# A change to a kernel

A Trainium2 kernel in Tile. Each change is traced through the code before it is run; then its result is given, and at the end why.

## The inputs

From the reference program:

~~~python
D_MODEL = 1024
BATCH = 1
SEQ = 512
DEPTH = 1
DEC_BATCH = 8
DEC_SEQ = 16
PAST_LEN = 1024
CHUNK = 64
A_GROUPS = 4
A_GDIM = 64
A_WIDTH = A_GROUPS * A_GDIM
SGU_LEN = 128
B_HEADS = 4
B_DK = 64
B_DV = 2 * B_DK
B_WIDTH = B_HEADS * B_DV
B_QK = B_HEADS * 2 * B_DK
QBLK = 128
C_HEADS = 4
C_DK = 64
C_DV = 64
C_WIDTH = C_HEADS * C_DV
CONV_W = 4
C_QKV = C_HEADS * (2 * C_DK + C_DV)
D_MIX = A_WIDTH + B_WIDTH + C_WIDTH
P_A = 2 * A_WIDTH
P_B = 2 * B_QK + B_WIDTH
P_C = C_QKV + C_WIDTH + 2 * C_HEADS
P_IN = P_A + P_B + P_C
PEER_HEADS = 8
PEER_NKEYS = 128
PEER_N = PEER_NKEYS * PEER_NKEYS
PEER_DQ = 256
PEER_TOPK = 16
PEER_BLOCK = 512
DN_ALPHA = (2 * DEPTH) ** 0.25
DN_BETA = (8 * DEPTH) ** -0.25
LN_EPS = 1e-5
kernel_name = "hybrid_stream_encoder_step"
_first_inputs = setup_inputs
_narrow_inputs = setup_inputs
~~~

The reference program's inputs, by name, type and shape:

~~~text
x_prompt: float32 [1, 512, 1024]
x_sample: float32 [8, 16, 1024]
cache_k: float32 [1, 8, 1024, 4, 128]
cache_v: float32 [1, 8, 1024, 4, 128]
state_gdn: float32 [1, 8, 4, 64, 64]
state_conv: float32 [1, 8, 3, 768]
c_prompt: float32 [1, 1024]
c_sample: float32 [8, 1024]
w_ada: float32 [1, 1024, 6144]
b_ada: float32 [1, 6144]
w_in: float32 [1, 1024, 3080]
sgu_ln_g: float32 [1, 4, 64]
sgu_ln_b: float32 [1, 4, 64]
sgu_w: float32 [1, 4, 128, 128]
sgu_b: float32 [1, 4, 128]
lam_q1: float32 [1, 64]
lam_k1: float32 [1, 64]
lam_q2: float32 [1, 64]
lam_k2: float32 [1, 64]
diff_norm_g: float32 [1, 128]
conv_w: float32 [1, 4, 768]
gdn_a_log: float32 [1, 4]
gdn_dt_bias: float32 [1, 4]
gdn_norm_g: float32 [1, 64]
w_out: float32 [1, 1024, 1024]
ln1_g: float32 [1, 1024]
ln1_b: float32 [1, 1024]
peer_wq: float32 [1, 1024, 2048]
peer_keys: float32 [1, 8, 2, 128, 128]
expert_u: float32 [1, 16384, 1024]
expert_v: float32 [1, 16384, 1024]
ln2_g: float32 [1, 1024]
ln2_b: float32 [1, 1024]
~~~

## The kernel

This version passes the check below. Parts that the changes do not touch are left out, as marked.

~~~python
import itertools
import math
from contextlib import ExitStack
import numpy as np
import concourse.bacc as bacc
import concourse.bass as bass
import concourse.tile as tile
from concourse import mybir
from concourse.bass_utils import run_bass_kernel_spmd
F32 = mybir.dt.float32
F32R = mybir.dt.float32r
BF16 = mybir.dt.bfloat16
U32 = mybir.dt.uint32
AF = mybir.ActivationFunctionType
ALU = mybir.AluOpType
AX = mybir.AxisListType
PSUM = bass.MemoryType.PSUM
DRAM = bass.MemoryType.DRAM
P = 128
D = 1024
NT = 5
NTOK = 640
NP = 512
NB = 8
TS = 16
PAST = 1024
NK = PAST + TS
ALPHA = 2.0 ** 0.25
EPS = 1e-5
LAM0 = 0.8 - 0.6 * math.exp(-0.3 * 0)
SLOPES = [2.0 ** (-2.0 * (h + 1)) for h in range(4)]
LEVELS = [1, 2, 4, 8, 16, 32]
NEG = -1e30
_C = {}
# ... lines 35 to 37 left out
    cols, parts, at = {}, [], 0
    def put(name, a):
        nonlocal at
        a = np.ascontiguousarray(a, np.float32).reshape(P, -1)
        cols[name] = (at, at + a.shape[1])
        parts.append(a)
        at += a.shape[1]
# ... lines 45 to 49 left out
    selp = np.zeros((P, P))
    sels = np.zeros((P, P))
# ... lines 52 to 74 left out
        same = (k // c) == (i // c)
# ... lines 76 to 85 left out
CST, COLS, NC_, NM_ = _consts()
def layout(I):
    f = lambda n: np.asarray(I[n])
    c = np.ascontiguousarray
    A = {}
# ... lines 91 to 95 left out
    same = ((r // 32)[:, None] == (i // 32)[None, :]) & ((r % TS)[:, None] == (i % 32)[None, :])
# ... lines 97 to 111 left out
    A["sgub"] = np.concatenate([bs, np.tile(bs[:TS], (NB, 1))], 1)
# ... lines 113 to 127 left out
OUTS = [
# ... lines 129 to 134 left out
def lanes(*gens):
    live = [[st, i, g, sc] for i, (g, st, sc) in enumerate(gens)]
    while live:
        live.sort(key=lambda r: (r[0], r[1]))
        r = live[0]
        try:
            c = next(r[2])
            r[0] += (1.0 if c is None else c) * r[3]
        except StopIteration:
            live.pop(0)
def body(tc, I, O, stop=None, dbg=None):
# ... lines 146 to 149 left out
    def T(pool, shape, tag, dt=F32, **kw):
        uid[0] += 1
        return pool.tile(list(shape), dt, tag=tag, name=f"{tag}_{uid[0]}", **kw)
    def pool(st, name, bufs=1, side="left"):
        return st.enter_context(tc.tile_pool(name=name, bufs=bufs, side=side, reuse_waits="tile"))
    def pspool(st, name):
        return st.enter_context(tc.tile_pool(name=name, bufs=1, space=PSUM, reuse_waits="tile"))
    def dump(name, ap, sl=None):
        if name in dbg:
            nc.sync.dma_start(out=dbg[name] if sl is None else dbg[name][sl], in_=ap)
    V, S, G, PE = nc.vector, nc.scalar, nc.gpsimd, nc.tensor
    def mm(out, lhsT, rhs, start=True, stop=True, **kw):
        PE.matmul(out, lhsT=lhsT, rhs=rhs, start=start, stop=stop, **kw)
    cp = pool(es, "cp")
    wk = pool(es, "wk", bufs=2)
    dp = es.enter_context(tc.tile_pool(name="dp", bufs=1, space=DRAM))
# ... lines 166 to 168 left out
    def C(name):
        a, b = COLS[name]
        return cst[:, a:b] if a < NC_ else mask[0][:, a - NC_:b - NC_]
    ident = C("ident")
    def transpose(out, in_):
        PE.transpose(out, in_, ident)
    def rsqrt(out, v, add, tag, mul=1.0):
        n = v.shape[1]
        x = T(wk, [P, n], f"rqx{tag}")
        V.tensor_scalar(out=x, in0=v, scalar1=add, scalar2=None, op0=ALU.add)
        y = T(wk, [P, n], f"rqy{tag}", U32)
        V.tensor_scalar(out=y, in0=x.bitcast(U32), scalar1=1, scalar2=None, op0=ALU.logical_shift_right)
        V.tensor_scalar(out=y, in0=y, scalar1=-1.0, scalar2=1597463007.0, op0=ALU.mult, op1=ALU.add)
        yf = y.bitcast(F32)
        a = T(wk, [P, n], f"rqa{tag}")
        for k in range(3):
            V.tensor_tensor(out=a, in0=yf, in1=yf, op=ALU.mult)
            V.scalar_tensor_tensor(out=a, in0=a, scalar=-0.5, in1=x, op0=ALU.mult, op1=ALU.mult)
            dst = out if k == 2 and mul == 1.0 else yf
            V.scalar_tensor_tensor(out=dst, in0=a, scalar=1.5, in1=yf, op0=ALU.add, op1=ALU.mult)
        if mul != 1.0:
            V.tensor_scalar(out=out, in0=yf, scalar1=mul, scalar2=None, op0=ALU.mult)
    def ln_norm(out, x, tag):
        st = T(wk, [P, 2, 6], tag + "st")
        for h in range(2):
            V.bn_stats(out=st[:, h, :], in_=x[:, h * 512:h * 512 + 512])
        mv = T(wk, [P, 2], tag + "mv")
        V.bn_aggr(out=mv, in_=st)
        rs = T(wk, [P, 1], tag + "rs")
        rsqrt(rs, mv[:, 1:2], EPS, tag)
        V.tensor_scalar(out=out, in0=x, scalar1=mv[:, 0:1], scalar2=rs, op0=ALU.subtract, op1=ALU.mult)
    def split(raw, hi, lo, e_lo):
        S.copy(out=hi, in_=raw)
        e_lo.tensor_tensor(out=lo, in0=raw, in1=hi.bitcast(F32), op=ALU.subtract)
    (y_p, y_s, nk_p, nv_p, ng_p, ncv_p, nk_s, nv_s, ng_s, ncv_s, nsgu) = O
    nk_out = [nk_p.rearrange("a b t h d -> (a b t) (h d)"), nk_s.rearrange("a b t h d -> (a b t) (h d)")]
    nv_out = [nv_p.rearrange("a b t h d -> (a b t) (h d)"), nv_s.rearrange("a b t h d -> (a b t) (h d)")]
    def tok_out(pair, t):
        return pair[0][t * P:(t + 1) * P, :] if t < 4 else pair[1]
    rw = pool(es, "rw")
# ... lines 209 to 214 left out
    def M(n):
        m_at[0] += n
        assert m_at[0] <= D
        return misc[:, m_at[0] - n:m_at[0]]
# ... lines 219 to 222 left out
    gm = {(2, 0): gm2[:, 0:512], (2, 1): gm2[:, 512:1024], (5, 0): gm5[:, 0:512], (5, 1): gm5[:, 512:1024]}
# ... lines 224 to 237 left out
    def yc(t, a, b):
        if t == 4:
            return ycs[:, a:b]
        return ya[:, t, a:b] if b <= 256 else ycp[t][:, a - 256:b - 256]
    def vtok(t, a, b):
        return vt[:, t, a:b] if t < 4 else vts.rearrange("p h d -> p (h d)")[:, a:b]
# ... lines 244 to 249 left out
    def xbuf(shape, dt=F32):
        uid[0] += 1
        t = rg.tile([P, D], F32, tag="x", name=f"x_{uid[0]}", bufs=3)
        n = int(np.prod(shape[1:]))
        v = t[0:shape[0], 0:n]
        if len(shape) == 3:
            v = v.rearrange("p (a b) -> p a b", a=shape[1])
        return v
    RAW = 8 * 264
    def load(ap):
        t = T(rg, [P, RAW], "raw", bufs=3)
        v = t[:, 0:ap.shape[1] * ap.shape[2]].rearrange("p (a b) -> p a b", a=ap.shape[1])
        nc.sync.dma_start(out=v, in_=ap)
        return v
    def modulate(put, xn, t, wsh, wsc, banks):
        for hf in range(2):
# ... lines 266 to 284 left out
    def fbank():
        return T(pp, [P, 512], "fp", bufs=3)
# ... lines 287 to 293 left out
    def ada_mm(pm, w, r):
        for g in range(4):
            mm(pm[32 * g:32 * g + 32, :], cT[:, 4 * r + g, :], w[:, g, :], r == 0, r == 1)
# ... lines 297 to 307 left out
        S.copy(out=ms, in_=pm)
# ... lines 309 to 316 left out
        V.tensor_scalar(out=modT[:, w4, half * 4:half * 4 + 4, :], in0=src,
                        scalar1=1.0 if which in (1, 4) else 0.0, scalar2=None, op0=ALU.add)
    def tail_off(gens):
        keep = []
        for g in gens:
            try:
                next(g)
                keep.append(g)
            except StopIteration:
                pass
        gens[:] = keep
    pend = []
    def x_tile(t):
        nc.sync.dma_start(out=xns[t], in_=I["x"][t * P:(t + 1) * P, :])
        ln_norm(xns[t], xns[t], "ln")
# ... lines 332 to 350 left out
    def split_w(raw):
        hi = T(rg, [P, RAW], "whi", F32R)
        lo = T(rg, [P, RAW], "wlo", F32R)
        n = raw.shape[1] * raw.shape[2]
        v = [x[:, 0:n].rearrange("p (a b) -> p a b", a=8) for x in (hi, lo)]
        split(raw, v[0], v[1], G)
        return v
    def unit_tok(w, t, n):
        pt = T(pp, [P, 512], "mm", bufs=4)
        r = slice(t * P, (t + 1) * P)
        k = 0
        for a, b in ((hTh, w[0]), (hTl, w[0]), (hTh, w[1])):
            for dc in range(8):
                mm(pt[:, 0:n], a[:, dc, r], b[:, dc, 0:n], k == 0, k == 23)
                k += 1
        return pt
    def unit_feat(w, c0):
        b2 = [T(pp, [P, 512], "mm", bufs=4) for _ in range(2)]
        k = 0
        for a, b in ((w[0], hTh), (w[0], hTl), (w[1], hTh)):
            for dc in range(8):
                for s in range(2):
                    mm(b2[s][:, 0:320], a[:, dc, c0:c0 + P], b[:, dc, 320 * s:320 * s + 320], k == 0, k == 23)
                k += 1
        return b2
    def f_z(pt, t, c):
        S.activation(zs[:, t, :], pt[:, 0:256], AF.Silu)
        V.tensor_copy(out=ab[:, t, :], in_=pt[:, 256:264])
        return
        yield
# ... lines 381 to 384 left out
        S.copy(out=pre[:, 3:323], in_=b2[0][:, 0:320])
        S.copy(out=pre[:, 323:515], in_=b2[1][:, 0:192])
        G.tensor_copy(out=prs[:, :, 0:3], in_=sconv[:, cc])
        S.copy(out=prs[:, :, 3:3 + TS], in_=b2[1][:, 192:320].rearrange("p (b t) -> p b t", b=NB))
        G.tensor_copy(out=tails[:, cc, 0:3], in_=pre[:, NP:NP + 3])
        G.tensor_copy(out=tails[:, cc, 3:27].rearrange("p (b t) -> p b t", b=NB), in_=prs[:, :, TS:TS + 3])
        cv = xbuf([P, NTOK])
        for src, dst in ((lambda j: pre[:, j:j + NP], cv[:, 0:NP]),
                         (lambda j: prs[:, :, j:j + TS], cv[:, NP:NTOK].rearrange("p (b t) -> p b t", b=NB))):
# ... lines 394 to 401 left out
        V.tensor_copy(out=qkv[:, 0:4, cc * P:(cc + 1) * P], in_=pt.rearrange("p (t c) -> p t c", t=4))
        S.copy(out=qkv[:, 4, cc * P:(cc + 1) * P], in_=pu[:, 0:P])
    def f_u(pt, t, c):
        S.activation(yc(t, 0, 256), pt[:, 0:256], AF.Gelu_apprx_tanh)
        return
        yield
# ... lines 408 to 411 left out
        st = T(wk, [P, 4, 6], "sgst")
        mv = T(wk, [P, 4, 2], "sgmv")
        rs = T(wk, [P, 4], "sgrs")
# ... lines 415 to 421 left out
        V.tensor_tensor(out=vg, in0=vg, in1=lng, op=ALU.mult)
        V.tensor_tensor(out=vg, in0=vg, in1=lnb, op=ALU.add)
# ... lines 424 to 434 left out
    def f_k(pt, t, c):
        kt = T(rg, [P, 256], "kt", bufs=3)
        S.copy(out=kt, in_=pt[:, 0:256])
        nc.scalar.dma_start(out=tok_out(nk_out, t)[:, 256 * c:256 * c + 256], in_=kt)
        yield
        pk = fbank()
        for h in range(2):
            transpose(pk[:, h * P:(h + 1) * P], kt[:, h * P:(h + 1) * P])
        dst = kT[:, 2 * c:2 * c + 2, t * P:(t + 1) * P] if t < 4 else kTs[:, 2 * c:2 * c + 2, :]
        V.tensor_copy(out=dst, in_=pk[:, 0:256].rearrange("p (h t) -> p h t", h=2))
    def f_v(pt, t, c):
        dst = vtok(t, 256 * c, 256 * c + 256)
        S.copy(out=dst, in_=pt[:, 0:256])
        nc.scalar.dma_start(out=tok_out(nv_out, t)[:, 256 * c:256 * c + 256], in_=dst)
        return
        yield
    def f_q(b2, h):
        S.activation(qT[:, h, 0:320], b2[0][:, 0:320], AF.Copy, scale=0.125)
        V.tensor_scalar(out=qT[:, h, 320:512], in0=b2[1][:, 0:192], scalar1=0.125, scalar2=None, op0=ALU.mult)
        V.tensor_scalar(out=qTs[:, h, :], in0=b2[1][:, 192:320], scalar1=0.125, scalar2=None, op0=ALU.mult)
        return
        yield
# ... lines 457 to 461 left out
    def fetch(i):
        if i < len(jobs):
            if jobs[i] == "ada":
                loaded[i] = [load(I["wada"][na[0], r]) for r in range(2)]
                na[0] += 1
            else:
                loaded[i] = load(I["w_z"] if jobs[i][0] == "z" else I["w_a"][jobs[i][0]])
    def prep(i):
        while i < len(jobs) and jobs[i] == "ada":
            i += 1
        if i < len(jobs) and i not in ready:
            ready[i] = split_w(loaded.pop(i))
# ... lines 474 to 479 left out
    def h_tile(t):
        hm = xbuf([P, 8, P])
        modulate(hm, xns[t], t, 0, 1, fbank)
        r = slice(t * P, (t + 1) * P)
        split(hm, hTh[:, :, r], hTl[:, :, r], V)
# ... lines 485 to 489 left out
        def bc4(ap):
            return ap.unsqueeze(1).to_broadcast([P, NT, 4])
# ... lines 492 to 494 left out
        V.tensor_tensor(out=xa, in0=ab[:, :, 0:4], in1=bc4(dtb), op=ALU.add)
        V.tensor_scalar(out=xm, in0=xa, scalar1=-1.0, scalar2=None, op0=ALU.mult)
        V.tensor_tensor(out=xm, in0=xm, in1=xa, op=ALU.max)
        S.activation(xe, xm, AF.Exp, scale=-1.0)
        V.tensor_scalar(out=xm, in0=xe, scalar1=2.0, scalar2=None, op0=ALU.add)
        V.reciprocal(out=xm, in_=xm)
        V.tensor_tensor(out=xe, in0=xe, in1=xm, op=ALU.mult)
        V.tensor_tensor(out=xm, in0=xe, in1=xe, op=ALU.mult)
        pol = T(wk, [P, NT, 4], "pol", bufs=1)
        V.tensor_scalar(out=pol, in0=xm, scalar1=1.0 / 17.0, scalar2=None, op0=ALU.mult)
        for q in (15, 13, 11, 9, 7, 5, 3):
            V.scalar_tensor_tensor(out=pol, in0=pol, scalar=1.0 / q, in1=xm, op0=ALU.add, op1=ALU.mult)
        V.scalar_tensor_tensor(out=pol, in0=pol, scalar=1.0, in1=xe, op0=ALU.add, op1=ALU.mult)
        V.tensor_scalar(out=xa, in0=xa, scalar1=0.0, scalar2=None, op0=ALU.max)
        V.scalar_tensor_tensor(out=xa, in0=pol, scalar=2.0, in1=xa, op0=ALU.mult, op1=ALU.add)
        ea = T(wk, [P, 4], "ea", bufs=1)
        S.activation(ea, alog, AF.Exp)
        V.tensor_scalar(out=ea, in0=ea, scalar1=-1.0, scalar2=None, op0=ALU.mult)
        V.tensor_tensor(out=g_all, in0=xa, in1=bc4(ea), op=ALU.mult)
        S.activation(beta, ab[:, :, 4:8], AF.Exp, scale=-1.0)
        V.tensor_scalar(out=beta, in0=beta, scalar1=1.0, scalar2=None, op0=ALU.add)
        V.reciprocal(out=beta, in_=beta)
        lq = T(wk, [P, 2, 64], "lq", bufs=1)
        V.tensor_tensor(out=lq, in0=small[:, 512:640].rearrange("p (a d) -> p a d", a=2),
                        in1=small[:, 640:768].rearrange("p (a d) -> p a d", a=2), op=ALU.mult)
        l2 = T(wk, [P, 2], "l2", bufs=1)
        V.tensor_reduce(out=l2, in_=lq, axis=AX.X, op=ALU.add)
        S.activation(l2, l2, AF.Exp)
        V.tensor_tensor(out=nlam, in0=l2[:, 1:2], in1=l2[:, 0:1], op=ALU.subtract)
        V.tensor_scalar(out=nlam, in0=nlam, scalar1=-LAM0, scalar2=None, op0=ALU.add)
        V.tensor_scalar(out=dng8, in0=dng, scalar1=1.0 - LAM0, scalar2=None, op0=ALU.mult)
# ... lines 526 to 566 left out
    for hf in range(2):
# ... lines 568 to 570 left out
        V.tensor_copy(out=tl[:, hf * 384:hf * 384 + 384], in_=pt[0:27, 0:384])
# ... lines 572 to 591 left out
    def attn_norm(pl, t, osb, sq):
        V.tensor_tensor(out=sq, in0=osb, in1=osb, op=ALU.mult)
        ss = T(wk, [P, 4], "oss")
        V.tensor_reduce(out=ss, in_=sq.rearrange("p (h d) -> p h d", h=4), axis=AX.X, op=ALU.add)
        V.tensor_scalar(out=ss, in0=ss, scalar1=1.0 / 128.0, scalar2=None, op0=ALU.mult)
        rs = T(wk, [P, 4], "ors")
        rsqrt(rs, ss, EPS, "at")
        for h in range(4):
            V.scalar_tensor_tensor(out=yc(t, 256 + h * P, 256 + (h + 1) * P), in0=osb[:, h * P:(h + 1) * P], scalar=rs[:, h:h + 1],
                                   in1=dng8, op0=ALU.mult, op1=ALU.mult)
    def attn_prompt(t, L):
        n = (t + 1) * P
        def bank():
            return T(pb, [P, 512], f"a{L}", bufs=2)
# ... lines 606 to 638 left out
    def h3(ap):
        return ap.rearrange("p (h d) -> p h d", d=64)
    def bch(ap, n=4):
        return ap.unsqueeze(2).to_broadcast([P, n, 64])
    def f4(x):
        return x.rearrange("p h i -> p (h i)")
    state_at = [0]
    def gdn(t, L):
        smp = t == 4
        A_, B_ = (C("A16"), C("B16")) if smp else (C("A64"), C("B64"))
        cm, nch = (C("cm16"), NB) if smp else (C("cm64"), 2)
        g, be = g_all[:, t, :], beta[:, t, :]
        def bank():
            return T(pb, [P, 512], f"g{L}", bufs=2)
        def W4(tag):
            return T(gp, [P, 4, P], tag + str(L))
        def W2(tag):
            return T(gp, [P, 256], tag + str(L))
# ... lines 657 to 705 left out
        pu = bank()
        for k, src in enumerate((qn, qg)):
            for p in range(2):
                transpose(pu[:, (2 * k + p) * P:(2 * k + p + 1) * P], src[:, p * P:(p + 1) * P])
# ... lines 710 to 721 left out
        V.tensor_tensor(out=f4(mt), in0=pm, in1=f4(gam), op=ALU.mult)
        xt = W4("S7")
        idb = ident.unsqueeze(1).to_broadcast([P, 4, P])
        V.tensor_tensor(out=xt, in0=mt, in1=C("L1").unsqueeze(1).to_broadcast([P, 4, P]), op=ALU.mult)
        V.tensor_tensor(out=xt, in0=idb, in1=xt, op=ALU.subtract)
        yield 0.9
        pq = bank()
# ... lines 729 to 734 left out
        def ct_for(i):
            if i < len(levels):
                cts[i] = W4("S2" if i % 2 else "S1")
                G.tensor_tensor(out=cts[i], in0=mt, in1=C(f"L{levels[i]}").unsqueeze(1).to_broadcast([P, 4, P]), op=ALU.mult)
        ct_for(0)
        yield 0.9
        px = bank()
        for h in range(4):
            transpose(px[:, h * P:(h + 1) * P], xt[:, h, :])
        x_ = W4("S4")
        S.copy(out=f4(x_), in_=px)
        yield 0.9
        for i, s in enumerate(levels):
            ct_for(i + 1)
            py = bank()
# ... lines 750 to 756 left out
            for h in range(4):
                mm(pz[:, h * P:(h + 1) * P], ysb[:, h, :], xt[:, h, :])
            if not last:
                pw = bank()
                for h in range(4):
                    mm(pw[:, h * P:(h + 1) * P], xt[:, h, :], ysb[:, h, :])
                V.tensor_tensor(out=f4(x_), in0=f4(x_), in1=pw, op=ALU.subtract)
            V.tensor_tensor(out=f4(xt), in0=f4(xt), in1=pz, op=ALU.subtract)
            yield 0.9 if last else 1.8
        pu2, pw2 = bank(), bank()
        for h in range(4):
            mm(pu2[:, h * 64:(h + 1) * 64], xt[:, h, :], vb[:, h * 64:(h + 1) * 64])
        for p in range(2):
            for par in range(2):
                h = 2 * p + par
                mm(pw2[64 * par:64 * par + 64, p * P:(p + 1) * P], kbg[:, h * 64:(h + 1) * 64], xt[:, h, :])
        u = W2("h1")
        S.copy(out=u, in_=pu2[:, 0:256])
        V.tensor_copy(out=wq_[:, :, 0, :], in_=pw2[:, 0:256].rearrange("p (a i) -> p a i", a=2))
        yield 1.5
        vn, oi = W2("h5"), W2("h6")
        if not smp:
            while state_at[0] < t:
                yield 0.5
            for c in range(2):
                r = slice(64 * c, 64 * c + 64)
                pws, po = bank(), bank()
                for p in range(2):
                    mm(pws[r, p * P:(p + 1) * P], wq_[:, p, 0, r], sbd[:, p, :])
                for p in range(2):
                    mm(po[r, p * P:(p + 1) * P], wq_[:, p, 1, r], sbd[:, p, :])
                V.tensor_tensor(out=vn[r, :], in0=u[r, :], in1=pws[r, 0:256], op=ALU.subtract)
                S.copy(out=oi[r, :], in_=po[r, 0:256])
                yield 0.8
                pst = bank()
                for p in range(2):
                    mm(pst[:, p * P:(p + 1) * P], kd[r, p * P:(p + 1) * P], vn[r, p * P:(p + 1) * P])
                for p in range(2):
                    for par in range(2):
                        q = slice(64 * par, 64 * par + 64)
                        V.scalar_tensor_tensor(out=sbd[q, p, q], in0=sbd[q, p, q], scalar=egl[q, c, 2 * p + par:2 * p + par + 1],
                                               in1=pst[q, p * P + 64 * par:p * P + 64 * par + 64], op0=ALU.mult, op1=ALU.add)
# ... lines 799 to 801 left out
        else:
            pws = bank()
            pv = pws.rearrange("p (a k b t) -> p a k b t", a=2, k=2, b=NB)
            for p in range(2):
                for par in range(2):
                    q = slice(64 * par, 64 * par + 64)
                    wv = wq_[q, p].rearrange("p k (b t) -> p k b t", b=NB)
                    for b in range(NB):
                        mm(pv[q, p, :, b, :], ssm[q, p, b, :], wv[:, :, b, :])
            wsb = W4("S1")
            V.tensor_copy(out=f4(wsb), in_=pws)
            yield 2
# ... lines 814 to 821 left out
            for p in range(2):
# ... lines 823 to 829 left out
                for par in range(2):
                    q = slice(64 * par, 64 * par + 64)
                    V.tensor_tensor(out=ssm[q, p], in0=ssm[q, p], in1=egl[q, :, 2 * p + par].unsqueeze(2).to_broadcast([64, NB, 64]), op=ALU.mult)
                yield 0.1
# ... lines 834 to 845 left out
        G.tensor_tensor(out=h3(zg), in0=h3(zs[:, t, :]), in1=gng.unsqueeze(1).to_broadcast([P, 4, 64]), op=ALU.mult)
        sq = f4(W4("S1"))
        V.tensor_tensor(out=sq[:, 0:256], in0=o, in1=o, op=ALU.mult)
        s4 = T(wk, [P, 4], f"gos{L}")
        V.tensor_reduce(out=s4, in_=h3(sq[:, 0:256]), axis=AX.X, op=ALU.add)
        V.tensor_scalar(out=s4, in0=s4, scalar1=1.0 / 64.0, scalar2=None, op0=ALU.mult)
        r4 = T(wk, [P, 4], f"gor{L}")
        rsqrt(r4, s4, EPS, f"go{L}")
        V.tensor_tensor(out=h3(o), in0=h3(o), in1=bch(r4), op=ALU.mult)
        V.tensor_tensor(out=yc(t, 768, 1024), in0=o, in1=zg, op=ALU.mult)
        yield 0.9
    def chain(*gens):
        for g in gens:
            yield from g
    lanes((chain(gdn(0, 0), gdn(2, 0)), 0, 1 / 55.0), (chain(gdn(4, 1), gdn(1, 1), gdn(3, 1)), 0.02, 1 / 75.0),
          (chain(attn_prompt(3, 0), attn_prompt(0, 0)), 0.05, 1 / 22.0), (chain(attn_prompt(2, 1), attn_prompt(1, 1)), 0.05, 1 / 22.0))
    for p in range(2):
        for par in range(2):
            q = slice(64 * par, 64 * par + 64)
            nc.scalar.dma_start(out=ng_p[0, 0, 2 * p + par], in_=sbd[q, p, q])
            nc.scalar.dma_start(out=ng_s[0, :, 2 * p + par].rearrange("b d e -> d b e"), in_=ssm[q, p])
    bx.close()
    px_.close()
    if stop == "b":
        dump("ycat", ya, (slice(None), slice(0, 4), slice(0, 256)))
        for t in range(4):
            dump("ycat", ycp[t][:, 0:768], (slice(None), t, slice(256, 1024)))
        dump("ycat", ycs[:, 0:256], (slice(None), 4, slice(0, 256)))
        dump("ycat", ycs[:, 768:1024], (slice(None), 4, slice(768, 1024)))
        rx.close(); es.close(); return
    x1d = T(dp, [NTOK, D], "x1d")
    dn = pool(es, "dn")
    h2h = T(dn, [P, 8, NP], "h2h", F32R)
# ... lines 879 to 881 left out
    def bank(tag):
        return T(pc, [P, 512], tag, bufs={"mm": 2, "sa": 3, "tp": 2, "so": 1}[tag])
    def lnp_load(pl, k, tag):
        t = T(pl, [P, D], tag, bufs=1)
        nc.scalar.dma_start(out=t, in_=I["lnp"][k:k + 1, :].partition_broadcast(P).rearrange("p a n -> p (a n)"))
        return t
    def gate_rows(pl, which, sm, tag):
        g = T(pl, [P, D], tag, bufs=1)
        for hf in range(2):
            pg = bank("tp")
            mm(pg, C(sm), gm[(which, hf)])
            S.copy(out=g[:, hf * 512:hf * 512 + 512], in_=pg)
        return g
    class Out:
        def __init__(self, st, side, name, tiles):
            self.p = pool(st, name, bufs=len(tiles), side=side)
            self.tiles = tiles
            self.rr = {}
        def rows(self):
            self.g1, self.b1 = (lnp_load(self.p, k, f"lnp{k}") for k in range(2))
        def gate(self):
            self.gt = gate_rows(self.p, 2, "selp" if self.tiles[0] < 4 else "sels", "gate1")
        def product(self, ts, tags):
            wo = []
            for cc in range(8):
                w = T(self.p, [P, D], "wo", bufs=4)
                nc.sync.dma_start(out=w, in_=I["w_out"][cc])
                wo.append(w)
            yT, xt = {}, {}
            for t in ts:
                xt[t] = T(self.p, [P, D], "xt")
                nc.sync.dma_start(out=xt[t], in_=I["x"][t * P:(t + 1) * P, :])
            for t in ts:
                yT[t] = T(self.p, [P, 8, P], "yT")
                for hf in range(2):
                    pt = bank("tp")
                    for k in range(4):
                        c0 = (4 * hf + k) * P
                        transpose(pt[:, k * P:(k + 1) * P], yc(t, c0, c0 + P))
                    (V.tensor_copy if hf else S.copy)(out=yT[t][:, 4 * hf:4 * hf + 4, :].rearrange("p c t -> p (c t)"), in_=pt)
                yield 1.7
            py = {t: [bank(tg), bank(tg)] for t, tg in zip(ts, tags)}
            for cc in range(8):
                for t in ts:
                    for hf in range(2):
                        mm(py[t][hf], yT[t][:, cc, :], wo[cc][:, hf * 512:hf * 512 + 512], cc == 0, cc == 7)
            for t in ts:
                rr = T(self.p, [P, D], "rr")
                for hf in range(2):
                    V.tensor_tensor(out=rr[:, hf * 512:hf * 512 + 512], in0=py[t][hf],
                                    in1=self.gt[:, hf * 512:hf * 512 + 512], op=ALU.mult)
                self.rr[t] = (rr, xt[t])
            yield 6.8 * len(ts)
        def norms(self, t):
            rr, xt = self.rr[t]
            V.scalar_tensor_tensor(out=rr, in0=xt, scalar=ALPHA, in1=rr, op0=ALU.mult, op1=ALU.add)
            ln_norm(rr, rr, "ln")
            V.tensor_tensor(out=rr, in0=rr, in1=self.g1, op=ALU.mult)
            V.tensor_tensor(out=xt, in0=rr, in1=self.b1, op=ALU.add)
            nc.scalar.dma_start(out=x1d[t * P:(t + 1) * P, :], in_=xt)
            ln_norm(rr, xt, "ln")
        def feat(self, t, hm):
            modulate(hm, self.rr[t][0], t, 2, 3, lambda: bank("tp"))
    b2 = ExitStack()
    sp = pool(b2, "sp")
    cx = ExitStack()
    oc = Out(cx, "right", "oc", [0, 1])
    oc.rows()
    oc.gate()
    qbd = T(sp, [P, NB, 4, 2, TS], "qbd")
    V.memset(qbd, 0.0)
    for m in range(2):
        q = slice(64 * m, 64 * m + 64)
        V.tensor_copy(out=qbd[q, :, :, m, :], in_=qTs[q].rearrange("p h (b t) -> p b h t", b=NB))
    csel = T(sp, [P, 2, P], "csel")
# ... lines 957 to 960 left out
    def attn_sample():
        ck, cv = {}, {}
        def fetch_k(b):
            for h in range(4):
                ck[b, h] = T(ac, [P, PAST], "acc", bufs=4)
                nc.sync.dma_start(out=ck[b, h], in_=I["ckT"][b, h])
        def fetch_v(b):
            for c in range(4):
                cv[b, c] = T(sp, [P, 2, 512], "cv", bufs=3)
                nc.sync.dma_start(out=cv[b, c], in_=I["cv"][b, c])
            vn = T(sp, [TS, 512], "vnk")
            nc.sync.dma_start(out=vn, in_=vtok(4, 0, 512)[b * TS:(b + 1) * TS, :])
            cv[b] = vn
        def scores(b):
# ... lines 975 to 980 left out
            s = T(sp, [P, NK], "s", bufs=2)
            mx = T(wk, [P, 3], "mxs")
            for c, (a, e) in enumerate(((0, 512), (512, 1024), (1024, NK))):
                V.tensor_tensor_reduce(out=s[:, a:e], in0=pss[c][:, 0:e - a], in1=als[:, a:e], scale=1.0, scalar=NEG,
                                       op0=ALU.add, op1=ALU.max, accum_out=mx[:, c:c + 1])
            nm = T(wk, [P, 2], "nms")
            V.tensor_reduce(out=nm[:, 0:1], in_=mx, axis=AX.X, op=ALU.max, negate=True)
            S.activation(s, s, AF.Exp, bias=nm[:, 0:1], accum_out=nm[:, 1:2])
            r = T(wk, [P, 2], "rs_s")
            V.reciprocal(out=r[:, 0:1], in_=nm[:, 1:2])
            V.tensor_tensor(out=r[:, 1:2], in0=r[:, 0:1], in1=nlam, op=ALU.mult)
# ... lines 992 to 995 left out
        def weights(s, cb):
            aT = T(sp, [P, 9, P], "aT")
            for c0 in (0, 4):
                pa = bank("sa")
                for c in range(4):
                    mm(pa[:, c * P:(c + 1) * P], s[:, (c0 + c) * P:(c0 + c + 1) * P], cb)
                S.copy(out=aT[:, c0:c0 + 4, :].rearrange("p c k -> p (c k)"), in_=pa)
            pa = bank("sa")
            mm(pa[0:TS, 0:P], s[:, PAST:NK], cb)
            S.copy(out=aT[0:TS, 8, :], in_=pa[0:TS, 0:P])
            return aT
        def values(b, aT):
            po = bank("so")
            for c in range(9):
                for h in range(4):
                    hs = slice(h * P, (h + 1) * P)
                    if c < 8:
                        mm(po[32 * h:32 * h + 32, 0:P], aT[:, c, 32 * h:32 * h + 32], cv[b, c // 2][:, c % 2, hs], c == 0, False)
                    else:
                        mm(po[32 * h:32 * h + 32, 0:P], aT[0:TS, c, 32 * h:32 * h + 32], cv[b][:, hs], False, True)
            ot = T(sp, [P, P], "ot", bufs=2)
            S.copy(out=ot, in_=po[:, 0:P])
            for h in range(4):
                nc.scalar.dma_start(out=osm[b * TS:(b + 1) * TS, h * P:(h + 1) * P], in_=ot[32 * h:32 * h + TS, :])
# ... lines 1020 to 1034 left out
    def h2_tile(t):
        hm = T(oc.p, [P, 8, P], "hm", bufs=1)
        oc.feat(t, hm)
        r = slice(t * P, (t + 1) * P)
        split(hm, h2h[:, :, r], h2l[:, :, r], G)
    def c_prompt():
# ... lines 1041 to 1059 left out
    def late(g, n):
        for k, c in enumerate(g):
            yield c
    lanes((c_prompt(), 0, 1.0), (gen_s, 52.0, 1.0)) if False else None
    cg = c_prompt()
    for _ in range(5):
        next(cg)
    lanes((cg, 0, 1.0), (itertools.islice(gen_s, 4), 6, 1.0))
    cx.close()
    rx.close()
# ... lines 1070 to 1073 left out
    gx = ExitStack()
    gq = pool(gx, "gq", side="right")
    scs = T(gq, [P, 16, P], "scs")
    gates = T(gq, [P, 4, P], "gates")
    i1f = T(gq, [P, 4, P], "i1f")
    i2f = T(gq, [P, 4, P], "i2f")
    iob = T(gq, [P, 16, 8], "iob", BF16)
    dx = ExitStack()
    qp = pool(dx, "qp", bufs=2, side="right")
    keysT = T(qp, [P, 16, P], "keysT", bufs=1)
    nc.sync.dma_start(out=keysT, in_=I["keysT"])
    V.tensor_copy(out=iob, in_=C("iota")[:, 0:16].unsqueeze(2).to_broadcast([P, 16, 8]))
    LOW = -3.0e38
    def top16(pl, vals, idx, src, n, tag):
        V.max(out=vals[:, 0:8], in_=src)
        V.max_index(out=idx[:, 0:8], in_max=vals[:, 0:8], in_values=src)
        rest = T(pl, [P, n], tag, bufs=2)
        V.match_replace(out=rest, in_to_replace=vals[:, 0:8], in_values=src, imm_value=LOW)
        V.max(out=vals[:, 8:16], in_=rest)
        V.max_index(out=idx[:, 8:16], in_max=vals[:, 8:16], in_values=rest)
    class Select:
        def __init__(self, pl, nt, eq):
            self.p, self.nt, self.eq = pl, nt, eq
            self.tib = T(pl, [P, nt, 2, 16, 8], "tib", BF16, bufs=1)
            self.bs = T(pl, [P, nt, 8, 16], "bs", bufs=1)
            self.bc = T(pl, [P, nt, 8, 16], "bc", U32, bufs=1)
        def half(self, k, sc):
            if k == 0:
                self.tv = T(self.p, [P, self.nt, 2, 16], "tv", bufs=2)
                self.ti = T(self.p, [P, self.nt, 2, 16], "ti", U32, bufs=2)
            for t in range(self.nt):
                top16(self.p, self.tv[:, t, k, :], self.ti[:, t, k, :], sc(t), P, "rest1")
                yield t
        def best(self, h):
            nt, tv = self.nt, self.tv
            V.tensor_copy(out=self.tib[:, :, :, :, h], in_=self.ti)
            cand = T(self.p, [P, nt, 80], "cand", bufs=1)
            for dst, a, b in ((cand[:, :, 0:16], tv[:, :, 0, 0:1].to_broadcast([P, nt, 16]), tv[:, :, 1, :]),
                              (cand[:, :, 72:80], tv[:, :, 0, 8:16], tv[:, :, 1, 0:1].to_broadcast([P, nt, 8]))):
                V.tensor_tensor(out=dst, in0=a, in1=b, op=ALU.add)
            V.tensor_tensor(out=cand[:, :, 16:72].rearrange("p t (a b) -> p t a b", a=7),
                            in0=tv[:, :, 0, 1:8].unsqueeze(3).to_broadcast([P, nt, 7, 8]),
# ... lines 1116 to 1119 left out
        def decode(self, t, gate_o, i1_o, i2_o):
# ... lines 1121 to 1132 left out
            pf = T(self.p, [P, P], "pf", bufs=1)
            sh = lambda x: x.rearrange("p (s h) -> p h s", h=8)
            V.tensor_copy(out=sh(kf), in_=ku)
            V.tensor_copy(out=sh(pf), in_=bc)
# ... lines 1137 to 1146 left out
            yield
            for k, dst in enumerate((i1_o, i2_o)):
                eq = self.eq()
                V.tensor_tensor(out=eq, in0=ab_[:, k, :].rearrange("p (s h) -> p s h", h=8).unsqueeze(2).to_broadcast([P, 16, 16, 8]),
                                in1=iob.unsqueeze(1).to_broadcast([P, 16, 16, 8]), op=ALU.is_equal)
                V.tensor_tensor(out=eq, in0=eq, in1=self.tib[:, t, k].unsqueeze(1).to_broadcast([P, 16, 16, 8]), op=ALU.mult)
                for n in (8, 4, 2):
                    V.tensor_tensor(out=eq[:, :, 0:n, :], in0=eq[:, :, 0:n, :], in1=eq[:, :, n:2 * n, :], op=ALU.add)
                V.tensor_tensor(out=dst.rearrange("p (s h) -> p s h", h=8), in0=eq[:, :, 0, :], in1=eq[:, :, 1, :], op=ALU.add)
                yield
    sel = Select(qp, 4, lambda: T(qp, [P, 16, 16, 8], "eq", BF16, bufs=1))
    def wq_load(j, n):
        w = T(qp, [P, 8, P], "wqr", bufs=2)
        nc.sync.dma_start(out=w, in_=I["wq"][j])
        return w
    def d_prompt():
        nextw = wq_load(0, 0)
        pend = None
        for j in range(17):
            if j < 16:
# ... lines 1167 to 1180 left out
                yield 5.1
            if pend is not None:
                jj, q0 = pend
                pt = bank("tp")
# ... lines 1185 to 1187 left out
                S.copy(out=sc.rearrange("p t k -> p (t k)"), in_=pt)
                for _ in sel.half(jj % 2, lambda t: sc[:, t, :]):
                    pass
                if jj % 2:
# ... lines 1192 to 1196 left out
    def c_sample():
        sx = ExitStack()
        oc2 = Out(sx, "left", "oc2", [4])
        oc2.rows()
        oc2.gate()
        yield 1.7
        yield from oc2.product([4], ["sa"])
# ... lines 1204 to 1206 left out
        yield 1.7
        for hf in range(2):
            pt = bank("sa")
            for k in range(4):
                transpose(pt[:, k * P:(k + 1) * P], h2T[:, 4 * hf + k, :])
            S.copy(out=h2s[:, hf * 512:hf * 512 + 512], in_=pt)
        sx.close()
        yield 1.7
    def tail_sample():
        yield from gen_s
        b2.close()
        yield from c_sample()
    lanes((d_prompt(), 0, 1 / 96.0), (tail_sample(), 0, 1 / 85.0))
    def d_sample():
        for j in range(16):
# ... lines 1222 to 1229 left out
            mm(pt[:, 0:P], qt, keysT[:, j, :])
            S.copy(out=scs[:, j, :], in_=pt[:, 0:P])
            yield 0.2
    def d_decode():
        for t in range(4):
            for _ in sel.decode(t, gates[:, t, :], i1f[:, t, :], i2f[:, t, :]):
                yield 7
    lanes((d_sample(), 0, 1.0), (d_decode(), 0, 1.0))
    if stop == "k":
        for k, v in (("gates", gates), ("i1f", i1f), ("i2f", i2f)):
            dump(k, v, (slice(None), slice(0, 4)))
        dump("h2T", h2T, (slice(None), slice(None), slice(512, 640)))
        dump("scs", scs)
        dx.close(); gx.close(); es.close(); return
    dx.close()
    NG = 32
    gd_ = T(dp, [NG, P, 16, 4, 32], "gdense")
    eu = pool(es, "eu")
    def u_load(n):
        w = T(eu, [P, 8, P], "ur", bufs=2)
        nc.sync.dma_start(out=w, in_=I["uT"][n])
        return w
    def u_split(w):
        hi = T(eu, [P, 8, P], "uh", F32R, bufs=2)
        lo = T(eu, [P, 8, P], "ul", F32R, bufs=2)
        split(w, hi, lo, G)
        return hi, lo
    def u_block(n, u, ga):
        pa = bank("mm")
        k = 0
        for a, b in ((u[0], h2h), (u[0], h2l), (u[1], h2h)):
            for dc in range(8):
                mm(pa, a[:, dc, :], b[:, dc, :], k == 0, k == 23)
                k += 1
        S.activation(ga, pa, AF.Gelu_apprx_tanh)
    uls, uhs, gas = {}, {}, {}
    PRE = 5
    pre = [T(ac, [P, 2, NP], "acc", bufs=4) for _ in range(3)]
    def prefill():
        uls[0] = u_load(0)
        uls[1] = u_load(1)
        uhs[0] = u_split(uls[0])
        yield 5
        for n in range(PRE):
            uls[n + 2] = u_load(n + 2)
            uhs[n + 1] = u_split(uls[n + 1])
            gas[n] = pre[n // 2][:, n % 2, :]
            u_block(n, uhs[n], gas[n])
            yield 5
    tx = ExitStack()
    tp = pool(tx, "tp", bufs=2, side="right")
    def table():
        for t in range(4):
            pt = bank("tp")
            for k, src in enumerate((i1f, i2f, gates)):
                transpose(pt[:, k * P:(k + 1) * P], src[:, t, :])
            sm = T(tp, [P, 3, P], "slots")
            S.copy(out=sm.rearrange("p k t -> p (k t)"), in_=pt[:, 0:384])
            iot = C("iota").unsqueeze(1).to_broadcast([P, 4, P])
            def slot(k, c):
                return sm[:, k, c:c + 4].unsqueeze(2).to_broadcast([P, 4, P])
            for c in range(4):
                stg = T(tp, [P, P, 32], "stg")
                for n0 in range(0, 32, 4):
# ... lines 1294 to 1298 left out
                    V.tensor_tensor(out=o2, in0=iot, in1=slot(1, col), op=ALU.is_equal)
                    pg = bank("sa")
                    for n in range(4):
                        mm(pg[:, n * P:(n + 1) * P], o2[:, n, :], o1[:, n, :])
                    S.copy(out=stg[:, :, n0:n0 + 4].rearrange("p i n -> p n i"), in_=pg.rearrange("p (n i) -> p n i", n=4))
                    yield 1
                nc.sync.dma_start(out=gd_[:, :, 4 * t + c].rearrange("g e i n -> e g (i n)"),
                                  in_=stg.rearrange("p (g i) n -> p g (i n)", g=NG))
    lanes((table(), 0, 1 / 128.0), (prefill(), 0, 1 / 31.0))
    tx.close()
    ex = ExitStack()
    ep = pool(ex, "ep", side="right")
    facc = T(rw, [P, D], "ycs")
    gs4 = T(gq, [P, 4, P], "gates")
    gs, act_s = gs4[:, 0, :], gs4[:, 1, :]
    ids = T(ep, [P, P], "ids", U32)
    V.memset(facc, 0.0)
    def gather(tab, s):
        r = T(rw, [P, D], "rows", bufs=3)
        G.indirect_dma_start(out=r, out_offset=None, in_=tab, in_offset=bass.IndirectOffsetOnAxis(ap=ids[:, s:s + 1], axis=0))
        return r
    def sample_select():
        sel = Select(ep, 1, lambda: T(ep, [P, 16, 16, 8], "vr", BF16, bufs=2))
        for h in range(8):
            for k in range(2):
                for _ in sel.half(k, lambda t: scs[:, 2 * h + k, :]):
                    yield
            for _ in sel.best(h):
                yield
        i1s, i2s = (T(gq, [P, 4, P], n)[:, 0, :] for n in ("i1f", "i2f"))
        for _ in sel.decode(0, gs, i1s, i2s):
            yield
        V.scalar_tensor_tensor(out=i1s, in0=i1s, scalar=128.0, in1=i2s, op0=ALU.mult, op1=ALU.add)
        V.tensor_copy(out=ids, in_=i1s)
    fetched = []
    nslot = [0]
    def issue(to):
        while nslot[0] < min(to, 2 * P):
            k, s = divmod(nslot[0], P)
            fetched.append((k, s, gather(I["v"] if k else I["u"], s)))
            nslot[0] += 1
    def consume():
        for k, s, r in fetched:
            if k == 0:
                V.tensor_tensor_reduce(out=r, in0=r, in1=h2s, scale=1.0, scalar=0.0, op0=ALU.mult, op1=ALU.add,
                                       accum_out=act_s[:, s:s + 1])
                if s == P - 1:
                    S.activation(act_s, act_s, AF.Gelu_apprx_tanh)
                    V.tensor_tensor(out=act_s, in0=act_s, in1=gs, op=ALU.mult)
            else:
                V.scalar_tensor_tensor(out=facc, in0=r, scalar=act_s[:, s:s + 1], in1=facc, op0=ALU.mult, op1=ALU.add)
        fetched.clear()
    def v_load(n):
        w = T(ep, [P, D], "vr", bufs=2)
        nc.sync.dma_start(out=w, in_=I["v"][n * P:(n + 1) * P, :])
        return w
    def v_split(w):
        hi = T(ep, [P, D], "vh", F32R, bufs=5)
        lo = T(ep, [P, D], "vl", F32R, bufs=5)
        split(w, hi, lo, V)
        return hi, lo
    ws, vls, vs = {}, {}, {}
    gts = {}
    def gt_load(g):
        gts[g] = T(rw, [P, 16, 4, 32], "gt")
        nc.sync.dma_start(out=gts[g], in_=gd_[g])
    def gate_block(n):
        ga = gas.pop(n)
        V.tensor_tensor(out=ga.rearrange("p (c n) -> p c n", c=16), in0=ga.rearrange("p (c n) -> p c n", c=16),
                        in1=gts[n // 4][:, :, n % 4, :], op=ALU.mult)
        wh = T(ep, [P, NP], "wh", F32R, bufs=5)
        wl = T(ep, [P, NP], "wl", F32R, bufs=5)
        split(ga, wh, wl, V)
        ws[n] = (wh, wl)
    NBLK = 128
    obanks = itertools.cycle(["sa", "tp", "sa", "tp", "sa", "so"])
    acc = []
    def out_group(g, order, after=None):
        first = g == 0
        if first:
            acc.extend(T(ac, [P, D], "acc", bufs=4) for _ in range(4))
        for t in range(4):
            for hf in range(2):
                po = bank(next(obanks))
                k = 0
                for n in range(4 * g, 4 * g + 4):
                    for a, b in ((0, 0), (0, 1), (1, 0)):
                        mm(po, ws[n][a][:, t * P:(t + 1) * P], vs[n][b][:, hf * 512:hf * 512 + 512], k == 0, k == 11)
                        k += 1
                dst = acc[t][:, hf * 512:hf * 512 + 512]
                if first:
                    S.copy(out=dst, in_=po)
                else:
                    V.tensor_tensor(out=dst, in0=dst, in1=po, op=ALU.add)
            if after is not None:
                after(t)
    gt_load(0)
    vls[0] = v_load(0)
    vls[1] = v_load(1)
    ssel = sample_select()
    S0, S1 = 9, 124
    def u_step(n):
        if n + 2 < NBLK:
            uls[n + 2] = u_load(n + 2)
        if n + 1 < NBLK:
            uhs[n + 1] = u_split(uls.pop(n + 1))
        gas[n] = T(ep, [P, NP], "ga", bufs=2)
        u_block(n, uhs.pop(n), gas[n])
    def v_step(n):
        if n + 1 < NBLK and n + 1 not in vls:
            vls[n + 1] = v_load(n + 1)
        vs[n] = v_split(vls.pop(n))
    mx_ = ExitStack()
    mx_.enter_context(tc.manual_schedule())
    for n in range(4):
        gate_block(n)
        v_step(n)
    gt_load(1)
    gate_block(4)
    u_step(PRE)
    out_group(0, None)
    gate_block(PRE)
    v_step(4)
    v_step(5)
    for n in range(PRE + 1, NBLK):
        consume()
        u_step(n)
        gate_block(n)
        if n < S0:
            for _ in itertools.islice(ssel, 10):
                pass
        if n % 4 == 0:
            out_group(n // 4 - 1, None)
        if n % 4 == 3 and n + 1 < NBLK:
            gt_load(n // 4 + 1)
        v_step(n)
        if n >= S0:
            issue(int(2 * P * min(1.0, (n + 1 - S0) / (S1 - S0))))
    consume()
    yo = y_p.rearrange("a t d -> (a t) d")
    ys = y_s.rearrange("b t d -> (b t) d")
    g2 = T(rw, [P, D], "rows", bufs=3)
    b2_ = T(rw, [P, D], "rows", bufs=3)
    for k, r in ((2, g2), (3, b2_)):
        nc.scalar.dma_start(out=r, in_=I["lnp"][k:k + 1, :].partition_broadcast(P).rearrange("p a n -> p (a n)"))
    def rows_of(sm):
        g = T(eu, [P, D], "ur", bufs=2)
        for hf in range(2):
            pg = bank("mm")
            mm(pg, C(sm), gm[(5, hf)])
            S.copy(out=g[:, hf * 512:hf * 512 + 512], in_=pg)
        return g
    def final(t, f, gate):
        xt = T(ep, [P, D], "vr", bufs=2)
        nc.sync.dma_start(out=xt, in_=x1d[t * P:(t + 1) * P, :])
        V.tensor_tensor(out=f, in0=f, in1=gate, op=ALU.mult)
        V.scalar_tensor_tensor(out=f, in0=xt, scalar=ALPHA, in1=f, op0=ALU.mult, op1=ALU.add)
        ln_norm(f, f, "ln")
        V.tensor_tensor(out=f, in0=f, in1=g2, op=ALU.mult)
        V.tensor_tensor(out=f, in0=f, in1=b2_, op=ALU.add)
        nc.sync.dma_start(out=yo[t * P:(t + 1) * P, :] if t < 4 else ys, in_=f)
    gate_p = rows_of("selp")
    final(4, facc, rows_of("sels"))
    out_group(NG - 1, None, lambda t: final(t, acc[t], gate_p))
    mx_.close()
    ex.close()
    gx.close()
    es.close()
def kernel(**inputs):
    A = layout(inputs)
    nc = bacc.Bacc("TRN2", target_bir_lowering=False, num_devices=1)
    arrays, I = {}, {}
    for n, a in A.items():
        arrays[f"in_{n}_dram"] = a
        I[n] = nc.dram_tensor(f"in_{n}_dram", a.shape, mybir.dt.from_np(a.dtype), kind="ExternalInput").ap()
    O = [nc.dram_tensor(f"out_{i}_dram", s, F32, kind="ExternalOutput").ap() for i, (_, s) in enumerate(OUTS)]
    with tile.TileContext(nc) as tc:
        body(tc, I, O)
    r = run_bass_kernel_spmd(nc, [arrays], core_ids=[0])
    return tuple(r.results[0][f"out_{i}_dram"] for i in range(len(OUTS)))
~~~

## The check

Each version is built for the chip and then run in the instruction-level simulator with its race detector on. The run must end, and the outputs must be finite and agree with the reference within bounds. A version can fail by a data race, a semaphore race, a deadlock, NaN or inf, wrong values, a read of memory that it has not written, or a refusal by the build. The simulator fills memory that was never written with NaN and refuses most reads of bytes that still belong to an earlier tile. Tile gives a tile its slot at its first write; tiles of one tag take their slots in the order in which the code first writes them, while other ready work may be reordered; a deadlock over slots is found when the kernel is built.

## Change 1, to the kernel above

~~~diff
--- before.py
+++ after.py
@@ -1373,7 +1373,7 @@
     NBLK = 128
     obanks = itertools.cycle(["sa", "tp", "sa", "tp", "sa", "so"])
     acc = []
-    def out_group(g, order, after=None):
+    def out_group(g, after=None):
         first = g == 0
         if first:
             acc.extend(T(ac, [P, D], "acc", bufs=4) for _ in range(4))
@@ -1388,15 +1388,17 @@
                 dst = acc[t][:, hf * 512:hf * 512 + 512]
                 if first:
                     S.copy(out=dst, in_=po)
-                else:
-                    V.tensor_tensor(out=dst, in0=dst, in1=po, op=ALU.add)
+                    continue
+                if after is not None:
+                    V.tensor_tensor(out=po, in0=po, in1=fin["p"][:, hf * 512:hf * 512 + 512], op=ALU.mult)
+                V.tensor_tensor(out=dst, in0=dst, in1=po, op=ALU.add)
             if after is not None:
                 after(t)
     gt_load(0)
     vls[0] = v_load(0)
     vls[1] = v_load(1)
     ssel = sample_select()
-    S0, S1 = 9, 124
+    S0, S1 = 13, 124
     def u_step(n):
         if n + 2 < NBLK:
             uls[n + 2] = u_load(n + 2)
@@ -1416,50 +1418,83 @@
     gt_load(1)
     gate_block(4)
     u_step(PRE)
-    out_group(0, None)
+    out_group(0)
     gate_block(PRE)
     v_step(4)
     v_step(5)
+    def base(t):
+        f = acc[t] if t < 4 else facc
+        xt = fin["x"][t % 2]
+        for h in range(2):
+            nc.sync.dma_start(out=xt[h], in_=x1d[t * P:(t + 1) * P, h * 512:h * 512 + 512])
+        V.tensor_tensor(out=f, in0=f, in1=fin["p" if t < 4 else "s"], op=ALU.mult)
+        for h in range(2):
+            r = slice(h * 512, h * 512 + 512)
+            V.scalar_tensor_tensor(out=f[:, r], in0=xt[h], scalar=ALPHA, in1=f[:, r], op0=ALU.mult, op1=ALU.add)
+    def final_a(t):
+        f = acc[t] if t < 4 else facc
+        st = T(wk, [P, 2, 6], "fst")
+        mv = T(wk, [P, 2], "fmv")
+        rs = T(wk, [P, 1], "frs")
+        nb = T(wk, [P, 1], "fnb")
+        for h in range(2):
+            V.bn_stats(out=st[:, h, :], in_=f[:, h * 512:h * 512 + 512])
+        V.bn_aggr(out=mv, in_=st)
+        rsqrt(rs, mv[:, 1:2], EPS, "f")
+        V.scalar_tensor_tensor(out=nb, in0=mv[:, 0:1], scalar=-1.0, in1=rs, op0=ALU.mult, op1=ALU.mult)
+        for h in range(2):
+            r = slice(h * 512, h * 512 + 512)
+            S.activation(f[:, r], f[:, r], AF.Identity, bias=nb, scale=rs)
+    def final_b(t, engines):
+        f = acc[t] if t < 4 else facc
+        dst = y_p.rearrange("a t d -> (a t) d")[t * P:(t + 1) * P, :] if t < 4 else y_s.rearrange("b t d -> (b t) d")
+        for h, e in enumerate(engines):
+            r = slice(h * 512, h * 512 + 512)
+            e.tensor_tensor(out=f[:, r], in0=f[:, r], in1=fin["g"][:, r], op=ALU.mult)
+            e.tensor_tensor(out=f[:, r], in0=f[:, r], in1=fin["b"][:, r], op=ALU.add)
+            nc.sync.dma_start(out=dst[:, r], in_=f[:, r])
+    def final(t):
+        final_a(t)
+        final_b(t, (G, V) if t == 3 else (G, G))
+    fin = {}
+    def final_rows():
+        gt2 = T(gq, [P, 2, D], "scs")
+        fin["p"], fin["s"] = gt2[:, 0, :], gt2[:, 1, :]
+        xr = T(rw, [P, D], "rows", bufs=3)
+        fin["x"] = [[xr[:, 0:512], xr[:, 512:1024]], [T(gq, [P, 512], n) for n in ("i1f", "i2f")]]
+        for k, n in ((2, "g"), (3, "b")):
+            fin[n] = T(rw, [P, D], "rows", bufs=3)
+            nc.sync.dma_start(out=fin[n], in_=I["lnp"][k:k + 1, :].partition_broadcast(P).rearrange("p a n -> p (a n)"))
+        for n, sm in (("p", "selp"), ("s", "sels")):
+            for hf in range(2):
+                pg = bank("mm")
+                mm(pg, C(sm), gm[(5, hf)])
+                S.copy(out=fin[n][:, hf * 512:hf * 512 + 512], in_=pg)
     for n in range(PRE + 1, NBLK):
         consume()
         u_step(n)
         gate_block(n)
         if n < S0:
-            for _ in itertools.islice(ssel, 10):
+            for _ in itertools.islice(ssel, 4):
                 pass
         if n % 4 == 0:
-            out_group(n // 4 - 1, None)
+            out_group(n // 4 - 1)
         if n % 4 == 3 and n + 1 < NBLK:
             gt_load(n // 4 + 1)
         v_step(n)
         if n >= S0:
             issue(int(2 * P * min(1.0, (n + 1 - S0) / (S1 - S0))))
-    consume()
-    yo = y_p.rearrange("a t d -> (a t) d")
-    ys = y_s.rearrange("b t d -> (b t) d")
-    g2 = T(rw, [P, D], "rows", bufs=3)
-    b2_ = T(rw, [P, D], "rows", bufs=3)
-    for k, r in ((2, g2), (3, b2_)):
-        nc.scalar.dma_start(out=r, in_=I["lnp"][k:k + 1, :].partition_broadcast(P).rearrange("p a n -> p (a n)"))
-    def rows_of(sm):
-        g = T(eu, [P, D], "ur", bufs=2)
-        for hf in range(2):
-            pg = bank("mm")
-            mm(pg, C(sm), gm[(5, hf)])
-            S.copy(out=g[:, hf * 512:hf * 512 + 512], in_=pg)
-        return g
-    def final(t, f, gate):
-        xt = T(ep, [P, D], "vr", bufs=2)
-        nc.sync.dma_start(out=xt, in_=x1d[t * P:(t + 1) * P, :])
-        V.tensor_tensor(out=f, in0=f, in1=gate, op=ALU.mult)
-        V.scalar_tensor_tensor(out=f, in0=xt, scalar=ALPHA, in1=f, op0=ALU.mult, op1=ALU.add)
-        ln_norm(f, f, "ln")
-        V.tensor_tensor(out=f, in0=f, in1=g2, op=ALU.mult)
-        V.tensor_tensor(out=f, in0=f, in1=b2_, op=ALU.add)
-        nc.sync.dma_start(out=yo[t * P:(t + 1) * P, :] if t < 4 else ys, in_=f)
-    gate_p = rows_of("selp")
-    final(4, facc, rows_of("sels"))
-    out_group(NG - 1, None, lambda t: final(t, acc[t], gate_p))
+        if n == NBLK - 3:
+            final_rows()
+            base(4)
+            base(1)
+        if n == NBLK - 2:
+            base(0)
+            base(3)
+            base(2)
+    final_a(4)
+    final_b(4, (G, G))
+    out_group(NG - 1, final)
     mx_.close()
     ex.close()
     gx.close()
~~~

### Trace

1. The diff, hunk by hunk.
- `out_group(g, after=None)` loses `order`. Its first-group branch ends in `continue`, and with `after` set, `po` is multiplied in PSUM by a half of `fin["p"]` before the add.
- `S0` goes from 9 to 13, and the `islice` step from 10 to 4.
- New functions are `base`, `final_a`, `final_b`, `final` and `final_rows`. They use `wk` tags `fst`, `fmv`, `frs`, `fnb` and `rqxf`/`rqyf`/`rqaf`, `gq` tags `scs`, `i1f` and `i2f`, `rw` tag `rows`, and PSUM tag `mm`.
- `final_rows`, `base(4)` and `base(1)` run at n = 125. `base(0)`, `base(3)` and `base(2)` run at n = 126.
- The trailing `consume()`, `rows_of` and the old `final` are removed. `final_a(4)`, `final_b(4, (G, G))` and `out_group(NG - 1, final)` close the kernel.

2. Signature. All printed calls are `out_group(0)`, `out_group(n // 4 - 1)` and `out_group(NG - 1, final)`. None passes `None` as `order`, and `final(t)` takes one argument. `fin = {}` stands after `out_group(0)`, but that call has `first` true and `continue`s before `fin` is named. For t = 0..3 it also skips `after`, which is None. Closed.

3. Does the sample selection still finish before the first gather? Formerly n = 6, 7, 8 took 10 steps each, 30 in all. Now n = 6..12 is 7 trips of 4, so 28. `islice(ssel, 4)` takes exactly four items. Per head, `half` yields once for each of two k with `nt` = 1, giving 2. `best` is partly left out. With one yield per tile it gives 1, so 8 × 3 = 24. `decode` shows one `yield` before its k loop and one per k, giving 3. That is 27 yields, and the 28th `next` runs the tail that writes `i1s` and then `V.tensor_copy(out=ids, in_=i1s)`. The count meets 28 exactly at n = 12.

4. Correction on the certainty of step 3: further yields inside the unprinted parts of `best` or `decode` cannot be excluded. The old 30 steps would tolerate two more and the new 28 none. The printed yields, with one for `best`, fit, so no fault is shown. This remains the thinnest margin of the change.

5. Slots of `vr` during `decode`. `eq` of the sample `Select` shares `vr`, bufs 2, with `v_load`. At n = 12 one slot holds `vls[12]`, not yet split, since `v_step(12)` comes later. Steps 25 to 28 all fall in that trip, so eq0 takes the free slot. Eq1 takes it again once eq0's last read, the add into `dst`, is done. In the old text the same two allocations fell together at n = 8 beside `vls[8]`, so the relative order of first writes is unchanged. Closed on a free-slot allocator, which the order described for slots allows.

6. Gathers. `issue(int(256 * min(1, (n + 1 - 13) / 111)))`. At n = 13 the target is int(2.306) = 2. At n = 14 it is 4, and at n = 15 it is 6. At n = 16 it is int(9.22) = 9, so three are issued. An increment of 2.306 can never give more than 3, and `rows` has three slots. `consume()` at the head of the next trip reads them before the next issue. At n = 123 the ratio is 111/111, so the target is 256.

7. Does removing the trailing `consume()` lose gathers? Those issued at n = 123 are consumed at the start of n = 124. At n = 124..127 `nslot` is already 256, so `fetched` stays empty. `facc` is therefore complete before `base(4)` at n = 125, and the activation over `act_s` at k = 0, s = 127 precedes every k = 1 item in list order. Closed.

8. Slot reuse in `final_rows`.
- `scs` was [P,16,P], 2048 floats, and `gt2` is [P,2,1024], also 2048. The last reader of the old tile is `sel.half`, in n ≤ 12.
- `i1f`/`i2f` hold 512 floats, and so do the new [P,512] tiles. The readers of `i1s` and `i2s` end at `ids`, also by n = 12.
- `rows` gets exactly three live tiles: g and b written by DMA, then `xr` in `base(4)`. All earlier row tiles were last read at n = 124.
No later gather asks for a slot, so nothing waits on these three. Each is written before its first read.

9. `mm` banks and gate rows. `pg` takes an `mm` slot after `u_block(125)` has been issued and its Gelu read. Four products go through two slots, each copied out by `S.copy`. `gm[(5, hf)]` and `C(sm)` are the same operands that `rows_of` used. Both halves of `fin["p"]` and `fin["s"]` are filled before `base(4)`.

10. Arithmetic of `base`. Before n = 125, groups 0..30 are in `acc`, since n = 124 runs `out_group(30)`. Then f becomes f·gate + ALPHA·x for t = 4, 1, 0, 3, 2, each once. The x slots by t % 2 are 0, 1, 0, 1, 0. A refill of `xr` follows the reads of the earlier content, and Tile orders that from the tile's accesses. Group 31 later adds po·gate, so the sum is (groups 0..31)·gate + ALPHA·x. At n = 127 no `out_group` runs inside the loop, since 127 % 4 = 3. Values agree.

11. Is the in-place PSUM product legal? `V.tensor_tensor(out=po, in0=po, in1=fin["p"]...)` has one PSUM tensor input and an fp32 output. The Trainium skill's PSUM page allows VectorE 4-byte writes, and only two PSUM inputs go wrong. The next add again has one. A later matmul in that bank starts with `k == 0`, so leftover data and written-bits do not matter. Both accesses are on `po`, so Tile waits between them and before the bank is handed over.

12. `final_a`. bn_stats over two halves of 512, aggregated, then rsqrt with EPS. `nb` = −mean·rs, and the activation gives rs·f + nb = (f − mean)·rs. The Trainium skill's ScalarE page gives `func(scale * in + bias)` with [128,1] pointers, so the form is legal. Identity appears among its functions. In-place halves match element for element.

13. `final_b`. `G.tensor_tensor` touches only SBUF (`acc`, `facc`, `fin` rows), so the GPSIMD bar on PSUM is not met. For t = 3 the second half runs on V over disjoint columns. Each half's DMA follows its add through Tile's dependency on f. All output rows, 4 × 128 and `y_s`, are written once per half.

14. Space. The new `wk` tags cost 7 × 2 slots: fst 64 B each, six others 32 B each, so 512 B per partition. Other reused tags keep their sizes. The total cannot be formed because `rw` is partly left out, and the growth is small.

15. Weighing. No certain fault was found. The riskiest new access is the first gather at n = 13 reading `ids`, closed by the 28 steps reaching `V.tensor_copy(out=ids, in_=i1s)` at n = 12. If hidden yields break that count, unwritten `ids` would be read. The next riskiest is `facc` in `base(4)`, closed by `consume()` at n = 124. The forecast is that the version passes.

Verdict before the run: it passes the check (chance of passing: 84 in 100).

### Result

The version passed the check.

## Why change 1 passed

A near version deadlocked:

~~~text
DeadlockException: Deadlock detected!
Tile ur_3826_19869 (needed by I-19872, InstTensorCopy from kernel.py::1467) is waiting for a slot of tag 'ur' of pool 'eu' (bufs=2); all of that tag's slots are held by ur_3810_19813, ur_3823_19862.
Tile mm_3832_19887 (needed by I-19888, InstMatmult from kernel.py::162) is waiting for a slot of tag 'mm' of pool 'psc' (bufs=2); all of that tag's slots are held by mm_3827_19870, mm_3828_19873.
If the tiles on a line above must be live at the same time, raise bufs= for their tag or give some of them another tag.
  line 1505, in kernel: with tile.TileContext(nc) as tc:
~~~

From that version to this one:

~~~diff
--- before.py
+++ after.py
@@ -1424,9 +1424,12 @@
     v_step(5)
     def base(t):
-        xt = fin["x"][:, t % 2, :]
-        nc.sync.dma_start(out=xt, in_=x1d[t * P:(t + 1) * P, :])
         f = acc[t] if t < 4 else facc
+        xt = fin["x"][t % 2]
+        for h in range(2):
+            nc.sync.dma_start(out=xt[h], in_=x1d[t * P:(t + 1) * P, h * 512:h * 512 + 512])
         V.tensor_tensor(out=f, in0=f, in1=fin["p" if t < 4 else "s"], op=ALU.mult)
-        V.scalar_tensor_tensor(out=f, in0=xt, scalar=ALPHA, in1=f, op0=ALU.mult, op1=ALU.add)
+        for h in range(2):
+            r = slice(h * 512, h * 512 + 512)
+            V.scalar_tensor_tensor(out=f[:, r], in0=xt[h], scalar=ALPHA, in1=f[:, r], op0=ALU.mult, op1=ALU.add)
     def final_a(t):
         f = acc[t] if t < 4 else facc
@@ -1456,10 +1459,12 @@
     fin = {}
     def final_rows():
-        fin["x"] = T(gq, [P, 2, D], "scs")
+        gt2 = T(gq, [P, 2, D], "scs")
+        fin["p"], fin["s"] = gt2[:, 0, :], gt2[:, 1, :]
+        xr = T(rw, [P, D], "rows", bufs=3)
+        fin["x"] = [[xr[:, 0:512], xr[:, 512:1024]], [T(gq, [P, 512], n) for n in ("i1f", "i2f")]]
         for k, n in ((2, "g"), (3, "b")):
             fin[n] = T(rw, [P, D], "rows", bufs=3)
             nc.sync.dma_start(out=fin[n], in_=I["lnp"][k:k + 1, :].partition_broadcast(P).rearrange("p a n -> p (a n)"))
         for n, sm in (("p", "selp"), ("s", "sels")):
-            fin[n] = T(eu, [P, D], "ur", bufs=2)
             for hf in range(2):
                 pg = bank("mm")
~~~

The easiest place to break was where `final_rows` puts the two gate rows. It runs at the end of the trip n = 125, after `u_step(125)` has loaded block 127 with `u_load`; that tile stays live until `u_split` in `u_step(126)`, later in the code.

The near version had `fin[n] = T(eu, [P, D], "ur", bufs=2)`. With the block-127 tile live, only one `ur` slot remained for two gate rows that are both kept for `base`. The message says so: I-19872 waits for `ur`, held by `ur_3810_19813` and `ur_3823_19862`, likely block 127 and gate "p". The waiting copy leaves `mm_3827_19870` and `mm_3828_19873` undrained, so matmul I-19888, likely of `u_block(126)`, gets no `mm` bank. The split that would free `ur` likely stands behind the stalled copy under `manual_schedule`; the message does not print that edge.

Here `gt2 = T(gq, [P, 2, D], "scs")` holds both rows. The old `scs` tile's last reader is `sel.half`, in the sample selection finished before the gathers, and nothing asks for `scs` later. The x buffers go to `rows`, whose three slots are free after `consume()` at n = 124, and to `i1f` and `i2f`, last read when `ids` is made. The slot rule is from the code and the message.

On a chip. No chip run of this version is shown, and a pass in the simulator leaves that open.

The trace in hindsight. The forecast was right. Step 8 decided it: `scs`, `i1f`, `i2f` and three `rows` tiles are free by n = 125, and step 9 follows the four gate products through two `mm` banks. Recounted: 7 × 4 = 28 selection steps, 256/111 = 2.306 gathers per trip, 512 B of new `wk` space.

Steps 3 and 5 rest on a guess of one yield in the partly omitted `best`, and on no further yields in `decode`; step 4 says so. The pass settles that doubt for this build: `ids` was ready. Step 15 ranked that count first, though the gate-row slots were the nearer danger; the trace did not compare them with the two `ur` slots.

To carry over. When long-lived tiles are allocated before a loop has ended, count the slots of their tag still held by prefetched tiles whose release stands later in the code. Then check that the copy waiting for a slot does not hold PSUM banks the next loop trip needs.
